# A change to a kernel

A Trainium2 kernel in raw Bass. Each change is traced through the code before it is run; then its result is given, and at the end why.

## The inputs

From the reference program:

~~~python
D_MODEL = 1024
BATCH = 1
SEQ = 512
DEPTH = 1
GRID_W = 64
NA_HEADS = 8
NA_HEAD_DIM = 64
NA_WIDTH = NA_HEADS * NA_HEAD_DIM
NA_KH_MAX = 8
NA_KW = 16
HY_WIDTH = 512
HY_ORDER = 2
HY_SHORT_K = 3
HY_EMB_DIM = 33
HY_FILTER_HIDDEN = 64
HY_FAST_DECAY_PCT = 0.3
HY_SLOW_DECAY_PCT = 1.5
HY_DECAY_TARGET = 1e-2
N_DIR = 2
N_BRANCH = 2
D_FF = 2816
QKV_COLS = 3 * NA_WIDTH
HY_COLS = (HY_ORDER + 1) * HY_WIDTH
GATE_COLS = N_BRANCH * D_MODEL
IN_COLS = QKV_COLS + HY_COLS + GATE_COLS
DN_ALPHA = (2 * DEPTH) ** 0.25
DN_BETA = (8 * DEPTH) ** -0.25
LN_EPS = 1e-5
kernel_name = 'hybrid_na2d_hyena_macaron_deepnorm'
~~~

The reference program's inputs, by name, type and shape:

~~~text
x: float32 [1, 512, 1024]
ln1_g: float32 [1, 1024]
ln1_b: float32 [1, 1024]
ffn1_w1: float32 [1, 1024, 2816]
ffn1_w3: float32 [1, 1024, 2816]
ffn1_w2: float32 [1, 2816, 1024]
w_in: float32 [1, 1024, 5120]
b_gate: float32 [1, 2048]
na_rpb: float32 [1, 8, 15, 31]
hy_short_w: float32 [1, 3, 1536]
hy_short_b: float32 [1, 1536]
hy_filt_w1: float32 [1, 33, 64]
hy_filt_b1: float32 [1, 64]
hy_filt_w2: float32 [1, 64, 64]
hy_filt_b2: float32 [1, 64]
hy_filt_w3: float32 [1, 64, 2048]
hy_filt_b3: float32 [1, 2048]
hy_filt_freq: float32 [1, 64]
hy_bias: float32 [1, 2, 512]
w_pa: float32 [1, 512, 1024]
w_pb: float32 [1, 512, 1024]
w_out: float32 [1, 1024, 1024]
ln2_g: float32 [1, 1024]
ln2_b: float32 [1, 1024]
ffn2_w1: float32 [1, 1024, 2816]
ffn2_w3: float32 [1, 1024, 2816]
ffn2_w2: float32 [1, 2816, 1024]
ln3_g: float32 [1, 1024]
ln3_b: float32 [1, 1024]
~~~

## The kernel

This version passes the check below. Parts that the changes do not touch are left out, as marked.

~~~python
from contextlib import ExitStack
import numpy as np
import concourse.bass as bass
from concourse import mybir
F32 = mybir.dt.float32
F32R = mybir.dt.float32r
ALU = mybir.AluOpType
ACT = mybir.ActivationFunctionType
AX = mybir.AxisListType
P = 128
D_MODEL, SEQ, D_FF = 1024, 512, 2816
GRID_W, KW, KH = 64, 16, 8
ROWS = SEQ // GRID_W
HEADS, HEAD_DIM = 8, 64
HY_WIDTH, HY_ORDER, EMB, HID = 512, 2, 33, 64
# ... lines 16 to 20 left out
CT = HY_WIDTH // P
TT = SEQ // P
# ... lines 23 to 30 left out
U_HYENA, U_Q, U_K, U_V, U_MIX, U_OUT = 0, 3 * CT, 4 * CT, 5 * CT, 6 * CT, 6 * CT + 3 * DT
# ... lines 32 to 34 left out
C_GATE = C_LN + 6 * DT
C_SW = C_GATE + 2 * DT
# ... lines 37 to 41 left out
KEYS = 2 * P
# ... lines 43 to 45 left out
class Steps:
    def __init__(self, eng, sem):
        self.eng, self.sem, self.n, self.turn, self.first = eng, sem, 0, None, 0
    def then(self, ins):
        ins.then_inc(self.sem, 1)
        self.n += 1
        self.eng.wait_ge(self.sem, self.n if self.turn is None else self.turn + self.n)
# ... lines 53 to 58 left out
def build(nc, xT, params, up1, down1, mix_units, up2, down2, ident, dft, feat, filt1, filt2, filt_cols,
          filt3, decay, rpb_seg, na_mask, out):
    with ExitStack() as ctx:
        base = (nc.sbuf_base + 63) // 64 * 64
        KB = 1024
        def at(name, shape, dt, offset):
            return nc.alloc_sbuf_tensor_at(name, shape, dt, offset=base + offset)
# ... lines 66 to 75 left out
        eye = at("eye", [P, P], F32, fixed + 1024)
        u_pad = at("u_pad", [P, SEQ + 2], F32, fixed + 1536)
        kernel_scale = at("kernel_scale", [P, HY_ORDER, CT], F32, fixed + 1536 + 2112)
# ... lines 79 to 82 left out
        R = fixed + 3712 + 576
# ... lines 84 to 100 left out
        z0 = at("z0", [P, CT, SEQ], F32, R)
        z1 = at("z1", [P, CT, SEQ], F32, R + 8 * KB)
        part2 = at("part2", [P, CT, SEQ], F32, R + 16 * KB)
        parts = [z0, z1, part2]
        w_f3 = at("w_f3", [HID + 1, 2 * HY_ORDER * HY_WIDTH], F32, R + 16 * KB)
# ... lines 106 to 112 left out
        zy_hi = at("zy_hi", [P, TT, HY_WIDTH], F32R, R + 80 * KB)
        zy_lo = at("zy_lo", [P, TT, HY_WIDTH], F32R, R + 88 * KB)
        spec_z = at("spec_z", [P, 2, 2, 2, HY_WIDTH], F32, R + 96 * KB)
        tap_pm = [at(f"tap_pm{n}", [P, 2, HY_WIDTH], F32, R + (112, 72)[n] * KB) for n in range(2)]
        tap_sq = [at(f"tap_sq{n}", [P, 2, HY_WIDTH], F32, R + (116, 76)[n] * KB) for n in range(2)]
        energy = at("energy", [P, HY_WIDTH], F32, R + 120 * KB)
# ... lines 119 to 127 stand in the diff
        mask_sb = at("mask_sb", [P, 3, KEYS], F32, R + 72 * KB)
        bias_sb = at("bias_sb", [P, 2, 3, KEYS], F32, R + 16 * KB)
        v_sb = at("v_sb", [P, 4, HEADS * HEAD_DIM], F32, R + 80 * KB)
        ya_hi = at("ya_hi", [P, CT, SEQ], F32R, R + 24 * KB)
        ya_lo = at("ya_lo", [P, CT, SEQ], F32R, R + 32 * KB)
        probs = at("probs", [P, 3, BLOCKS, KEYS], F32, R + 96 * KB)
        probsT = at("probsT", [P, 2, 2 * KEYS], F32, R + 108 * KB)
# ... lines 135 to 141 left out
        ps = [ctx.enter_context(nc.psum_tensor(f"ps{n}", [P, SEQ], F32)) for n in range(8)]
# ... lines 143 to 147 left out
        unit_hi, unit_lo, ring_freed = sem("unit_hi"), sem("unit_lo"), sem("ring_freed")
# ... lines 149 to 162 left out
        proj_freed, pad_ready, conv_ready = sem("proj_freed"), sem("pad_ready"), sem("conv_ready")
# ... lines 164 to 169 left out
        sin_products, spec_made, spec_hi_ready, spec_ready = (
            sem("sin_products"), sem("spec_made"), sem("spec_hi_ready"), sem("spec_ready"))
        inv_mm, inv_ready, gated = sem("inv_mm"), sem("inv_ready"), sem("gated")
        yb_hi_ready, yb_ready = sem("yb_hi_ready"), sem("yb_ready")
        qk_ready, vt_ready, v_mm, v_ready = sem("qk_ready"), sem("vt_ready"), sem("v_mm"), sem("v_ready")
        bias_ready, score_mm, scored, max_ready, exp_ready, prob_ready = (
            sem("bias_ready"), sem("score_mm"), sem("scored"), sem("max_ready"), sem("exp_ready"),
# ... lines 177 to 181 left out
        SHIFT_TILES = 4
        SHIFT_AFTER = (6, 5, 6)
        UNIT0 = {"ffn1": 0, "mix": FFN_UNITS, "ffn2": FFN_UNITS + MIX_UNITS}
        SLOT0 = {"ffn1": 0, "mix": FFN_SLOTS, "ffn2": FFN_SLOTS + MIX_UNITS}
# ... lines 186 to 193 stand in the diff
            for q in range(4):
                if q < 2:
                    sp.dma_start(raw[:, q, 0:UP_W], up1[q]).then_inc(raw_loaded[q], 16)
                sp.dma_start(y[:, 2 * q:2 * q + 2, :], xT[:, 2 * q:2 * q + 2, :]).then_inc(x_loaded[q], 16)
            sp.dma_start(par[:], params).then_inc(small_loaded, 16)
            sp.dma_start(eye[:], ident).then_inc(small_loaded, 16)
# ... lines 200 to 203 left out
            def units(src, width, n, first):
                with sp.Fori(0, n // 2) as i:
                    for s in range(2):
                        sp.wait_ge(unit_lo, i * 2 + (first + s - 1))
                        sp.dma_start(raw[:, s, 0:width], src[i * 2 + s]).then_inc(raw_loaded[s], 16)
            def ffn(up, down, u0):
                skip = 2 if u0 == 0 else 0
                units(up[skip:], UP_W, UP_UNITS - skip, u0 + skip)
                units(down, DOWN_W, DOWN_UNITS, u0 + UP_UNITS)
            ffn(up1, down1, 0)
            u0 = UNIT0["mix"]
            units(mix_units[0:4], UP_W, 4, u0)
            sp.wait_ge(ring_freed, used("ffn1", FFN_SLOTS))
# ... lines 217 to 219 left out
            units(mix_units[4:U_MIX], UP_W, U_MIX - 4, u0 + 4)
# ... lines 221 to 223 left out
            units(mix_units[U_MIX:], UP_W, MIX_UNITS - U_MIX, u0 + U_MIX)
# ... lines 225 to 230 left out
        def _(pool):
            pool.sem_inc(ring_freed, SLOTS)
            def split(slot, width, raw_slot, unit):
# ... lines 234 to 236 left out
                pool.tensor_tensor(lo, raw[:, raw_slot, 0:width], hi.bitcast(F32), ALU.subtract
# ... lines 238 to 246 left out
            def centre(n):
                pool.wait_ge(offset_ready, 2 * n + 1)
                pool.wait_ge(squared, (n + 1) * DT)
                for d in range(DT // 2, DT):
                    pool.tensor_tensor(y[:, d, :], y[:, d, :], mean_left[:], ALU.subtract).then_inc(centred, 1)
# ... lines 252 to 266 left out
            u0 = UNIT0["mix"]
            mix_lo_done = [0]
            def mix_lo(n):
                while mix_lo_done[0] <= n:
                    m = mix_lo_done[0]
                    split(m % SLOTS, UP_W, m % 2, u0 + m)
                    mix_lo_done[0] += 1
# ... lines 274 to 285 left out
            def sin_terms(o, kt):
                zs = spec_z[:, kt, 1]
                if kt == 0:
                    pool.wait_ge(spec_freed, 12 + 4 * o)
                if o or kt:
                    pool.wait_ge(spec_made, 2 * (2 * o + kt))
                pool.tensor_tensor(prod[1][:], zs, spec_k[o][:, kt, 1], ALU.mult).then_inc(sin_products, 1)
                pool.tensor_tensor(zs, zs, spec_k[o][:, kt, 0], ALU.mult).then_inc(sin_products, 1)
            mix_lo(1)
            centre(0)
            mix_lo(3)
# ... lines 297 to 311 stand in the diff
            for h in range(HEADS):
                if h >= 2:
                    pool.wait_ge(scored, 2 * (h - 1))
                pos = 0
                for c0, cols in ((8, 8), (8, 8), (16, 16), (0, 16), (16, 16), (0, 16), (16, 8), (16, 8)):
                    w = ROWS * cols
                    seg = bass.AP(seg_sb[:].tensor, seg_sb[:, h, c0:c0 + 1].offset,
                                  [list(seg_sb[:].ap[0]), [2 * KW - 1, ROWS], [1, cols]])
# ... lines 320 to 324 left out
            up_units(MIX_UNITS - U_MIX - 4, u0 + U_MIX + 4)
# ... lines 326 to 335 left out
        def _(pe):
            def mm3(out_ps, lhs_hi, lhs_lo, rhs_hi, rhs_lo, start, stop, **kw):
                pe.matmul(out_ps, lhs_hi, rhs_hi, start=start, stop=False, **kw)
                pe.matmul(out_ps, lhs_hi, rhs_lo, start=False, stop=False, **kw)
                return pe.matmul(out_ps, lhs_lo, rhs_hi, start=False, stop=stop, **kw)
# ... lines 341 to 343 left out
            def unit_times(slot, out_ps, mov_hi, mov_lo, tiles=DT, first=0, start=True, stop=True):
                for k in range(tiles):
                    w_hi, w_lo = tile_of(slot, k + first)
                    last = mm3(out_ps, w_hi, w_lo, mov_hi(k), mov_lo(k), start and k == 0,
                               stop and k == tiles - 1)
                return last
            x_tile = (lambda k: x_hi[:, k, :], lambda k: x_lo[:, k, :])
            def first_pair(unit0, x_count):
                for k0 in range(0, DT, 2):
                    for s in range(2):
# ... lines 354 to 360 left out
                        if k == DT - 1:
                            last.then_inc(ring_freed, 1)
            def ffn_up(f, unit0, x_count):
                def turn(i, parts_of_turn):
                    for s in parts_of_turn:
# ... lines 366 to 368 left out
                        unit_times(s, ps[s][:], *x_tile).then_inc(ring_freed, 1)
# ... lines 370 to 374 left out
            def ffn_down(f, r0, unit0):
                def out_tile(p, i=0):
                    pe.wait_ge(res_freed, i * 2 + (r0 + p + 1))
                    for half in range(2):
# ... lines 379 to 386 left out
                        last.then_inc(ring_freed, 2)
# ... lines 388 to 415 left out
            u0 = UNIT0["mix"]
            def project(n):
                pe.wait_ge(proj_freed, n + 1)
                pe.wait_ge(unit_lo, u0 + n + 1)
                unit_times(n % SLOTS, ps[n % 2][:], *x_tile).then_inc(ring_freed, 1)
            def filter_tile(n):
# ... lines 422 to 426 left out
                tokens = hid[:, t * P:(t + 1) * P]
                for way in range(2):
                    col = (way * HY_ORDER + o) * HY_WIDTH
# ... lines 430 to 436 stand in the diff
                        if v - v0 >= 2:
                            pe.wait_ge(spec_freed, v - 1)
                        for odd in range(2):
                            for t in range(2):
                                hi, lo = (w[:, 2 * rs + odd, t, kt * P:(kt + 1) * P] for w in (dft_hi, dft_lo))
                                s_hi, s_lo = src(rs, 2 * odd + t)
                                last = mm3(ps[2 + 2 * rs + odd][:], hi, lo, s_hi, s_lo, t == 0, t == 1)
                        last.then_inc(spec_mm, 1)
            taps = lambda rs, t: (taps_hi[:, rs, t, :], taps_lo[:, rs, t, :])
            z_of = lambda rs, t: (zy_hi[:, t, :], zy_lo[:, t, :])
            def energy_sum(o):
                pe.wait_ge(energy_ready, (2 * TT - 1) * (o + 1))
                for c in range(CT):
# ... lines 450 to 457 stand in the diff
                        pe.wait_ge(energy_eps, 1)
                    for c in range(CT):
                        last = pe.transpose(ps[6 + t % 2][:, c * P:(c + 1) * P],
                                            parts[o][:, c, t * P:(t + 1) * P], eye[:])
                    last.then_inc(zt_ready, 1)
            def inverse(o, kt):
                for rs in range(2):
                    pe.wait_ge(spec_ready, 4 * o + 2 * kt + rs + 1)
                    for c in range(CT):
                        cols = slice(c * P, (c + 1) * P)
                        for odd, mat in ((0, 4 + rs), (1, 1 + 2 * rs)):
                            a = 2 * rs + odd
                            first = kt == 0 and odd == 0 and rs == 0
                            last = mm3(ps[2 + c][:, odd * HALF:(odd + 1) * HALF],
                                       zy_hi[:, a, cols], zy_lo[:, a, cols],
                                       dft_hi[:, mat, kt, :], dft_lo[:, mat, kt, :],
                                       first, kt == 1 and rs == 1, skip_group_check=True)
                        if kt == 1 and rs == 1:
                            last.then_inc(inv_ready, 1)
                    if kt == 0:
                        last.then_inc(inv_mm, 1)
            pe.wait_ge(proj_freed, 2)
# ... lines 480 to 485 left out
            for n in range(2, TT):
                project(n)
                filter_tile(n)
# ... lines 489 to 538 stand in the diff
                    else:
                        pe.matmul(bank[:, col:col + P], q, kT[row, h // 2, 3 * P:4 * P], start=True, stop=True)
                        last = pe.matmul(bank[:, col + P:col + KEYS], q, kT[row, h // 2, 0:P],
# ... lines 542 to 544 left out
            def turn_probs(h):
                for j in range(2):
# ... lines 547 to 549 left out
                    for n in range(4):
                        last = pe.transpose(ps[4 + j][:, n * P:(n + 1) * P],
                                            probs[:, h % 3, 2 * j + n // 2, (n % 2) * P:(n % 2 + 1) * P], eye[:])
                    last.then_inc(pt_mm, 1)
            def values(h):
                if h % 2 == 0 and h >= 4:
                    pe.wait_ge(ya_ready, h // 2 - 1)
# ... lines 557 to 575 stand in the diff
            ya_t = (lambda k: ya_hi[:, k, :], lambda k: ya_lo[:, k, :])
            yb_t = (lambda k: yb_hi[:, k, :], lambda k: yb_lo[:, k, :])
            with pe.Fori(0, 2) as i:
                for d in range(4):
                    b0 = 4 - 4 * (d % 2)
                    pe.wait_ge(m_made, i * 4 + (d + 1))
                    for m in range(3):
                        n = 3 * d + m
                        pe.wait_ge(unit_lo, i * 12 + (u0 + U_MIX + n + 1))
                        if m < 2:
                            last = unit_times(n % SLOTS, ps[b0 + m][:], *x_tile)
                        else:
                            pe.wait_ge(ya_ready, CT)
                            pe.wait_ge(yb_ready, CT)
                            unit_times(n % SLOTS, ps[b0 + 2][:], *ya_t, tiles=CT)
                            last = unit_times(n % SLOTS, ps[b0 + 3][:], *yb_t, tiles=CT, first=CT)
                        last.then_inc(ring_freed, 1)
            for d in range(DT):
# ... lines 594 to 602 left out
                last.then_inc(ring_freed, 1)
# ... lines 604 to 610 left out
        def _(act):
            def split_x(pairs):
                for q in pairs:
                    act.wait_ge(x_loaded[q], 16)
                    for d in (2 * q, 2 * q + 1):
                        act.activation(x_hi[:, d, :], y[:, d, :], ACT.Copy).then_inc(x_hi_ready, 1)
            def unit_hi_of(width, slot, raw_slot, nth_load, slots_taken):
                act.wait_ge(raw_loaded[raw_slot], nth_load * 16)
                act.wait_ge(ring_freed, slots_taken)
                act.activation(ring_hi[:, slot * UP_W:slot * UP_W + width], raw[:, raw_slot, 0:width],
                               ACT.Copy).then_inc(unit_hi, 1)
# ... lines 622 to 628 left out
            def mix_hi(n):
                while mix_hi_done[0] <= min(n, MIX_UNITS - 1):
                    up_hi("mix", mix_hi_done[0])
                    mix_hi_done[0] += 1
            def ffn_up(f):
                phase = ("ffn1", "ffn2")[f]
                def tile(j, p, i):
                    act.wait_ge(ring_freed, i * 4 + used(phase, 2 * j + 2))
                    act.activation(act_gate[p], ps[2 * p][:], ACT.Silu).then_inc(gate_ready, 1)
                    act.wait_ge(up_freed, i * 2 + (2 + f * FT + j + 1))
                    act.activation(h_hi[:, i * 2 + j, :], h_prod[p], ACT.Copy).then_inc(h_hi_ready, 1)
# ... lines 640 to 655 left out
            def layer_norm(n, last):
# ... lines 657 to 675 left out
                act.activation(mean_left[:], MEAN[:], ACT.Copy).then_inc(offset_ready, 1)
# ... lines 677 to 699 left out
            act.activation(dft_hi[:], dft_raw[:], ACT.Copy).then_inc(dft_hi_ready, 1)
            act.wait_ge(mean_set, 3)
            def pad_part(n):
                part, c = n // CT, n % CT
                mix_hi(n + AHEAD)
                if n > 8:
                    act.wait_ge(conv_ready, n - 1)
                elif n >= 1:
                    act.wait_ge(conv_ready, n)
                act.wait_ge(ring_freed, used("mix", n + 1))
                act.activation(pad_of(n)[:, 1:SEQ + 1], ps[n % 2][:], ACT.Copy).then_inc(pad_ready, 1)
                act.activation(parts[part][:, c, :].rearrange("p (two s) -> p s two", two=2),
                               ps[n % 2][:].rearrange("p (s two) -> p s two", two=2), ACT.Identity,
                               scale=par[:, C_SW + 3 * CT + n:C_SW + 3 * CT + n + 1],
                               bias=par[:, C_SB + n:C_SB + n + 1]).then_inc(pad_ready, 1)
                act.wait_ge(pad_ready, 2 * n + 2)
                act.sem_inc(proj_freed, 1)
            def by_group(dst, bank):
                act.activation(dst[:, 0:P].rearrange("p (s r w) -> p s r w", s=2, w=8),
                               bank.rearrange("p (r s w) -> p s r w", s=8, w=8)[:, 0:8:7], ACT.Copy)
                return act.activation(dst[:, P:].rearrange("p (g r w) -> p g r w", g=3, w=KW),
                                      bank.rearrange("p (r w) -> p r w", w=GRID_W)[:, :, 8:56].rearrange(
                                          "p r (g w) -> p g r w", w=KW), ACT.Copy)
            def tap_hi(n):
                act.wait_ge(taps_made, n + 1)
                if n == TT:
                    act.wait_ge(spec_mm, 4)
                if n >= 2:
                    act.wait_ge(energy_ready, 2 * (n - 1) - 1 - (n - 2) // TT)
                act.activation(taps_hi[:, :, n % TT, :], tap_pm[n % 2][:], ACT.Copy).then_inc(taps_hi_ready, 1)
                act.activation(tap_sq[n % 2][:], tap_pm[n % 2][:], ACT.Square).then_inc(taps_hi_ready, 1)
            def spec_evac(v0):
                for v in range(v0, v0 + 4):
                    act.wait_ge(spec_mm, v + 1)
# ... lines 734 to 750 stand in the diff
                    act.wait_ge(spec_made, 4 * o + 2 * kt + rs + 1)
                    if kt:
                        act.wait_ge(inv_mm, 2 * o + rs + 1)
                    act.activation(zy_hi[:, 2 * rs:2 * rs + 2, :], spec_z[:, kt, rs], ACT.Copy
                                   ).then_inc(spec_hi_ready, 1)
            def take_qk(n):
                m = n - 3 * CT
                mix_hi(n + AHEAD)
                act.wait_ge(ring_freed, used("mix", n + 1))
                if m < CT:
                    act.activation(qT[:, m, :].rearrange("p (b r w) -> p b r w", r=ROWS, w=KW),
                                   ps[n % 2][:].rearrange("p (r b w) -> p b r w", r=ROWS, w=KW),
                                   ACT.Copy).then_inc(qk_ready, 1)
                else:
# ... lines 765 to 801 stand in the diff
                    last = act.activation(probs[:, h % 3, b, :], probs[:, h % 3, b, :], ACT.Exp,
                                          bias=neg_max[:, h, b:b + 1], accum_out=row_sum[:, h, b:b + 1])
# ... lines 804 to 809 stand in the diff
                    act.wait_ge(pt_mm, 2 * h + j + 1)
                    if h >= 1:
                        act.wait_ge(pv_mm, 2 * (h - 1) + j + 1)
                    act.activation(probsT[:, j, :], ps[4 + j][:], ACT.Copy).then_inc(pt_ready, 1)
                if h + 2 < HEADS:
                    exp_scores(h + 2)
# ... lines 816 to 822 stand in the diff
                act.wait_ge(ring_freed, used("mix", U_MIX + 3 * (d + 1)))
                b0 = 4 - 4 * (d % 2)
                for br, dst in ((0, gate_a), (1, gate_b)):
                    col = C_GATE + br * DT + d
                    last = act.activation(dst[:, d % 2, :], ps[b0 + br][:], ACT.Sigmoid, bias=par[:, col:col + 1])
                last.then_inc(gates_ready, 1)
                act.wait_ge(m_made, 2 + d + 1)
                act.activation(m_hi[:, d, :], gate_a[:, d % 2, :], ACT.Copy).then_inc(m_hi_ready, 1)
            mix_hi(MIX_UNITS - 1)
# ... lines 832 to 835 left out
        def _(dve):
            step = Steps(dve, dve_step)
# ... lines 838 to 841 left out
            dve.sem_inc(up_freed, 2)
            dve.sem_inc(res_freed, 2)
            dve.sem_inc(m_made, 2)
            dve.sem_inc(proj_freed, 2)
            def ffn_up(f):
                with dve.Fori(0, FT // 2) as i:
                    for p in range(2):
# ... lines 849 to 852 left out
                        dve.tensor_tensor(h_lo[:, i * 2 + p, :], h_prod[p], h_hi[:, i * 2 + p, :].bitcast(F32),
                                          ALU.subtract).then_inc(h_ready, 1)
            def residual(r0, scale, phase, slot0, slots):
                n = r0 // RESIDUAL_TILES
                S = SHIFT_AFTER[n]
                for d in range(DT):
                    if d < S:
                        dve.wait_ge(ring_freed, used(phase, slot0 + (d + 1) * slots))
# ... lines 861 to 863 left out
                        step.then(dve.scalar_tensor_tensor(y[:, d, :], x_lo[:, d, :].bitcast(F32), scale,
                                                           y[:, d, :], ALU.mult, ALU.add))
                        if d == 1:
                            step.then(dve.tensor_tensor(y_sum[:], y[:, 0, :], y[:, 1, :], ALU.add))
# ... lines 868 to 873 left out
                    if d == S - 1:
# ... lines 875 to 879 left out
                        for e in range(S):
                            dve.tensor_tensor(y[:, e, :], y[:, e, :], shift[:], ALU.subtract).then_inc(shifted, 1)
# ... lines 882 to 891 left out
                    if d >= S:
                        dve.wait_ge(ring_freed, used(phase, slot0 + (d + 1) * slots))
# ... lines 894 to 901 left out
            def layer_norm(n, eps, last):
# ... lines 903 to 915 left out
                def low(d):
                    dve.wait_ge(x_hi_ready, (n + 1) * DT + d + 1)
                    b = par[:, (2 * n + 1) * DT + d:(2 * n + 1) * DT + d + 1]
                    dve.scalar_tensor_tensor(x_lo[:, d, :], y[:, d, :], b, x_hi[:, d, :].bitcast(F32),
                                             ALU.add, ALU.subtract).then_inc(x_ready, 1)
# ... lines 921 to 941 left out
            for d in range(DT):
                if d == 2:
                    dve.wait_ge(unit_lo, 1)
                    dve.wait_ge(unit_hi, 2)
                    dve.tensor_tensor(ring_lo[:, UP_W:2 * UP_W], raw[:, 1, 0:UP_W],
                                      ring_hi[:, UP_W:2 * UP_W].bitcast(F32), ALU.subtract).then_inc(unit_lo, 1)
# ... lines 948 to 954 left out
            def short_conv(n):
                part, c = n // CT, n % CT
                dst = parts[part][:, c, :].rearrange("p (two s) -> p s two", two=2)
                dve.wait_ge(pad_ready, 2 * n + 2)
                for tap in (0, 2):
                    col = C_SW + tap * 3 * CT + n
                    src = pad_of(n)[:, tap:tap + SEQ].rearrange("p (s two) -> p s two", two=2)
                    last = dve.scalar_tensor_tensor(dst, src, par[:, col:col + 1], dst, ALU.mult, ALU.add)
                    if tap == 0:
                        step.then(last)
                last.then_inc(conv_ready, 1)
            def sum_filters():
                dve.wait_ge(mixer_loaded, 48)
                w = HY_ORDER * HY_WIDTH
                step.then(dve.tensor_tensor(w_f3[:, 0:w], w_f3[:, 0:w], w_f3[:, w:], ALU.add))
                dve.scalar_tensor_tensor(w_f3[:, w:], w_f3[:, w:], -2.0, w_f3[:, 0:w], ALU.mult, ALU.add
                                         ).then_inc(w_f3_ready, 1)
            def tap_tile(n):
                t, pm = n % TT, tap_pm[n % 2]
                dve.wait_ge(filt_mm, n + 1)
                b0 = 2 + 2 * (n % 2)
                if n >= 2:
                    dve.wait_ge(taps_ready, n - 1)
                    dve.wait_ge(taps_hi_ready, 2 * (n - 1))
                dve.tensor_tensor(pm[:, 0, :], decay_sb[:, t, :], ps[b0][:], ALU.mult)
                last = dve.tensor_tensor(pm[:, 1, :], decay_sb[:, t, :], ps[b0 + 1][:], ALU.mult)
                if t == 0:
                    step.then(last)
                    step.then(dve.tensor_tensor(pm[0:1, 0, :], pm[0:1, 0, :], pm[0:1, 1, :], ALU.add))
                    step.then(dve.tensor_scalar(pm[0:1, 1, :], pm[0:1, 0, :], 0.5, None, ALU.mult))
                    last = dve.tensor_scalar(pm[0:1, 0, :], pm[0:1, 0, :], 0.5, None, ALU.mult)
                last.then_inc(taps_made, 1)
            def tap_low(n):
                dve.wait_ge(taps_hi_ready, 2 * n + 1)
                dve.tensor_tensor(taps_lo[:, :, n % TT, :], tap_pm[n % 2][:],
                                  taps_hi[:, :, n % TT, :].bitcast(F32), ALU.subtract).then_inc(taps_ready, 1)
            def kernel_energy():
                dve.wait_ge(energy_mm, 2)
                dve.tensor_scalar(kernel_scale[:].rearrange("p o c -> p (o c)"), ps[7][:, 0:HY_ORDER * CT],
                                  float(D_MODEL / 2 * SEQ ** 2), 1e-12 * SEQ ** 2, ALU.mult, ALU.add
                                  ).then_inc(energy_eps, 1)
            def spec_evac(v0, dst):
                for v in range(v0, v0 + 4):
                    kt, rs = (v - v0) // 2, v % 2
                    dve.wait_ge(spec_half, v + 1)
                    odd = ps[3 + 2 * rs][:]
                    dve.tensor_tensor(dst[:, kt, rs, 0, :], half_spec[:], odd, ALU.add)
                    if rs == 0:
                        last = dve.tensor_tensor(dst[:, kt, rs, 1, :], half_spec[:], odd, ALU.subtract)
                    else:
# ... lines 1005 to 1010 stand in the diff
                    dve.wait_ge(spec_freed, 12 + 4 * o)
                step.then(dve.tensor_tensor(prod[0][:], zr, kr, ALU.mult))
                step.then(dve.tensor_tensor(prod[2][:], zr, ks, ALU.mult))
                for rs, src in ((0, prod[0]), (1, prod[2])):
                    dve.wait_ge(sin_products, 4 * o + 2 * kt + rs + 1)
                    if rs == 0:
# ... lines 1017 to 1031 stand in the diff
                step.then(dve.tensor_scalar(z, z, par[:, col:col + 1], None, ALU.mult))
                dve.wait_ge(inv_ready, o * CT + c + 1)
                step.then(dve.scalar_tensor_tensor(z, ps[2 + c][:], kernel_scale[:, o, c:c + 1], z,
                                                   ALU.mult, ALU.add))
# ... lines 1036 to 1092 stand in the diff
                if h >= 3:
                    dve.wait_ge(pt_mm, 2 * (h - 2))
# ... lines 1095 to 1101 stand in the diff
                dve.tensor_reduce(neg_max[:, h, :], probs[:, h % 3], AX.X, ALU.max, negate=True
                                  ).then_inc(max_ready, 1)
            def softmax_back(h):
                dve.wait_ge(exp_ready, BLOCKS * (h + 1))
                step.then(dve.reciprocal(row_inv[:, h, :], row_sum[:, h, :]))
                for b in range(BLOCKS):
                    last = dve.tensor_scalar(probs[:, h % 3, b, :], probs[:, h % 3, b, :],
                                             row_inv[:, h, b:b + 1], None, ALU.mult)
                    if b % 2:
# ... lines 1111 to 1120 stand in the diff
                if h % 2 == 0 and h >= 2:
                    ya_low(h // 2 - 1)
                if h + 2 < HEADS:
                    softmax_front(h + 2)
            ya_low(CT - 1)
            for d in range(DT):
# ... lines 1127 to 1129 left out
                step.then(dve.tensor_tensor(gate_b[:, s, :], gate_b[:, s, :], ps[b0 + 3][:], ALU.mult))
                dve.tensor_tensor(gate_a[:, s, :], gate_a[:, s, :], gate_b[:, s, :], ALU.add).then_inc(m_made, 1)
                dve.wait_ge(m_hi_ready, d + 1)
                dve.tensor_tensor(m_lo[:, d, :], gate_a[:, s, :], m_hi[:, d, :].bitcast(F32), ALU.subtract
                                  ).then_inc(m_ready, 1)
            residual(RESIDUAL_TILES, ALPHA, "mix", U_OUT, 1)
# ... lines 1136 to 1178 left out
def _col_tiles(w, first, n):
    kt = w.shape[0] // P
# ... lines 1181 to 1240 left out
~~~

## The check

Each version is built for the chip and then run in the instruction-level simulator with its race detector on. The run must end, and the outputs must be finite and agree with the reference within bounds. A version can fail by a data race, a semaphore race, a deadlock, NaN or inf, wrong values, a read of memory that it has not written, or a refusal by the build. The simulator fills memory that was never written with NaN and refuses most reads of bytes that still belong to an earlier tile.

## Change 1, to the kernel above

~~~diff
--- before.py
+++ after.py
@@ -119,9 +119,10 @@
         half_spec = at("half_spec", [P, HY_WIDTH], F32, R + 126 * KB + 64)
         u_pad1 = at("u_pad1", [P, SEQ + 2], F32, R + 124 * KB)
         prod = [at(f"prod{n}", [P, 2, HY_WIDTH], F32, R + (112 + 4 * n) * KB) for n in range(3)]
+        yb = at("yb", [P, CT, SEQ], F32, R + 96 * KB)
         yb_hi = at("yb_hi", [P, CT, SEQ], F32R, R + 112 * KB)
         yb_lo = at("yb_lo", [P, CT, SEQ], F32R, R + 120 * KB)
-        vT = at("vT", [P, CT, SEQ], F32, R + 88 * KB)
+        vT = at("vT", [P, CT, SEQ], F32, R)
         qT = at("qT", [P, CT, SEQ], F32, R + 48 * KB)
         kT = at("kT", [P, CT, SEQ], F32, R + 56 * KB)
         seg_sb = at("seg_sb", [P, HEADS, SEG], F32, R + 64 * KB)
@@ -186,8 +187,12 @@
         def pad_of(n):
             return u_pad1 if n >= 8 and n % 2 == 0 else u_pad
         AHEAD = 3
+        V_BANK = (0, 6, 7, 1)
         def used(phase, slots):
             return SLOTS + SLOT0[phase] + slots
+        FILL = (((8,), (9,), (10, 11), (12, 13), (14,)),
+                ((15,), (16,), (17, 18), (19, 20), (21,)))
+        assert [n for o in FILL for part in o for n in part] == list(range(2 * CT, 6 * CT - 2))
         block = ctx.enter_context(nc.Block())
         @block.sync
         def _(sp):
@@ -297,15 +302,15 @@
             pool.wait_ge(mixer_loaded, 48)
             pool.wait_ge(dft_hi_ready, 1)
             pool.tensor_tensor(dft_lo[:], dft_raw[:], dft_hi[:].bitcast(F32), ALU.subtract).then_inc(dft_ready, 1)
-            for n in range(2 * TT):
-                mix_lo(AHEAD + (n if n <= TT else (n + TT) // 2))
+            for n, units in enumerate((1, 1, 2, 3, TT + 1, TT + 1, TT + 2, TT + 2)):
+                mix_lo(AHEAD + units)
                 energy_tile(n)
-            mix_lo(AHEAD + TT + 2)
+            mix_lo(AHEAD + FILL[0][2][0])
             for o in range(HY_ORDER):
                 sin_terms(o, 0)
-                mix_lo((12, 17)[o])
+                mix_lo(AHEAD + FILL[o][2][1])
                 sin_terms(o, 1)
-                mix_lo((15, 19)[o])
+                mix_lo(AHEAD + (FILL[1][2][0] if o == 0 else 6 * CT - 3))
             mix_lo(U_MIX + 3)
             pool.wait_ge(na_loaded, 32)
             pool.wait_ge(gated, 2 * CT)
@@ -430,7 +435,7 @@
                     last = pe.matmul(ps[2 + 2 * (n % 2) + way][:], tokens, w_f3[:, col:col + HY_WIDTH],
                                      start=True, stop=True)
                 last.then_inc(filt_mm, 1)
-            def spectrum(v0, src, kinds):
+            def spectrum(v0, src):
                 for kt in range(2):
                     for rs in range(2):
                         v = v0 + 2 * kt + rs
@@ -450,8 +455,8 @@
                     last = pe.matmul(ps[7][:, o * CT + c:o * CT + c + 1], energy[:, c * P:(c + 1) * P], mean_of[:, 0:1],
                                      start=True, stop=True)
                 last.then_inc(energy_mm, 1)
-            def turn_z(o):
-                for t in range(TT):
+            def turn_z(o, tiles):
+                for t in tiles:
                     if t >= 2:
                         pe.wait_ge(z_ready, o * TT + t - 1)
                     if o == 0 and t == 1:
@@ -489,50 +494,44 @@
             project(TT)
             pe.wait_ge(dft_ready, 1)
             pe.wait_ge(taps_ready, TT)
-            spectrum(0, taps, 2)
+            spectrum(0, taps)
             energy_sum(0)
+            project(TT + 1)
             filter_tile(TT)
             filter_tile(TT + 1)
-            project(TT + 1)
+            project(TT + 2)
             filter_tile(TT + 2)
             filter_tile(TT + 3)
-            project(TT + 2)
+            project(TT + 3)
             pe.wait_ge(conv_ready, CT)
             pe.wait_ge(taps_ready, 2 * TT)
-            spectrum(4, taps, 2)
+            spectrum(4, taps)
             energy_sum(1)
-            FILL = (((7, 8, 9), (10,), (11,)), ((12, 13, 14), (15,), (16, 17, 18, 19)))
+            def fill(o, part):
+                for n in FILL[o][part]:
+                    project(n)
             for o in range(HY_ORDER):
                 if o:
                     pe.wait_ge(gated, CT)
-                turn_z(o)
+                turn_z(o, (0, 1))
+                fill(o, 0)
+                turn_z(o, (2, 3))
+                fill(o, 1)
                 pe.wait_ge(z_ready, (o + 1) * TT)
-                spectrum(8 + 4 * o, z_of, 1)
-                for n in FILL[o][0]:
-                    project(n)
+                spectrum(8 + 4 * o, z_of)
+                fill(o, 2)
                 pe.wait_ge(spec_freed, 12 + 4 * o)
                 inverse(o, 0)
-                for n in FILL[o][1]:
-                    project(n)
+                fill(o, 3)
                 inverse(o, 1)
-                for n in FILL[o][2]:
-                    project(n)
-            for n in range(5 * CT, 6 * CT):
-                project(n)
-            for g in range(TT):
-                pe.wait_ge(vt_ready, CT)
-                if g >= 2:
-                    pe.wait_ge(v_ready, g - 1)
-                for c in range(CT):
-                    last = pe.transpose(ps[6 + g % 2][:, c * P:(c + 1) * P], vT[:, c, g * P:(g + 1) * P], eye[:])
-                last.then_inc(v_mm, 1)
+                fill(o, 4)
             def score(h):
                 if h >= 2:
                     pe.wait_ge(scored, 2 * (h - 1))
                 row = slice((h % 2) * HEAD_DIM, (h % 2 + 1) * HEAD_DIM)
                 for b in range(BLOCKS):
                     q = qT[row, h // 2, b * P:(b + 1) * P]
-                    bank, col = ps[2 * (h % 2) + b // 2], (b % 2) * KEYS
+                    bank, col = ps[(6, 2)[h % 2] + b // 2], (b % 2) * KEYS
                     if b < 3:
                         last = pe.matmul(bank[:, col:col + KEYS], q, kT[row, h // 2, b * P:(b + 2) * P],
                                          start=True, stop=True)
@@ -557,19 +556,30 @@
                 for b in range(BLOCKS):
                     if b % 2 == 0:
                         pe.wait_ge(pt_ready, 2 * h + b // 2 + 1)
-                    out_ps = ps[6 + (h // 2) % 2][(h % 2) * HEAD_DIM:(h % 2 + 1) * HEAD_DIM, b * P:(b + 1) * P]
+                    out_ps = ps[(h // 2) % 2][(h % 2) * HEAD_DIM:(h % 2 + 1) * HEAD_DIM, b * P:(b + 1) * P]
                     for n in range(2):
                         col = (b % 2) * KEYS + n * P
                         last = pe.matmul(out_ps, v_sb[:, (b + n) % 4, h * HEAD_DIM:(h + 1) * HEAD_DIM],
                                          probsT[:, b // 2, col:col + P], start=n == 0, stop=n == 1)
                     if b % 2:
                         last.then_inc(pv_mm, 1)
-            pe.wait_ge(v_ready, 4)
-            pe.wait_ge(qk_ready, 2 * CT)
+            pe.wait_ge(qk_ready, CT + 1)
             score(0)
+            project(6 * CT - 2)
+            project(6 * CT - 1)
+            pe.wait_ge(gated, 2 * CT)
             score(1)
+            pe.wait_ge(vt_ready, CT)
+            pe.wait_ge(scored, 2)
+            pe.wait_ge(proj_freed, 6 * CT + 2)
+            for g in range(TT):
+                for c in range(CT):
+                    last = pe.transpose(ps[V_BANK[g]][:, c * P:(c + 1) * P], vT[:, c, g * P:(g + 1) * P], eye[:])
+                last.then_inc(v_mm, 1)
             for h in range(HEADS):
                 turn_probs(h)
+                if h == 0:
+                    pe.wait_ge(v_ready, TT)
                 if h + 2 < HEADS:
                     score(h + 2)
                 values(h)
@@ -734,17 +744,22 @@
                     if v >= 1:
                         act.wait_ge(spec_freed, v)
                     act.activation(half_spec[:], ps[2 + 2 * (v % 2)][:], ACT.Copy).then_inc(spec_half, 1)
-            for n in range(TT):
+            for n in (0, 1):
+                pad_part(n)
+            for n in (0, 1):
+                tap_hi(n)
+            for n in (2, 3):
                 pad_part(n)
                 tap_hi(n)
             pad_part(TT)
             spec_evac(0)
+            pad_part(TT + 1)
             tap_hi(TT)
             tap_hi(TT + 1)
-            pad_part(TT + 1)
+            pad_part(TT + 2)
             tap_hi(TT + 2)
             tap_hi(TT + 3)
-            pad_part(TT + 2)
+            pad_part(TT + 3)
             spec_evac(4)
             def product_hi(o, kt):
                 for rs in range(2):
@@ -765,37 +780,37 @@
                     by_group(kT[:, m - CT, :], ps[n % 2][:]).then_inc(qk_ready, 1)
                 act.wait_ge(qk_ready, m + 1)
                 act.sem_inc(proj_freed, 1)
-            for o in range(HY_ORDER):
-                for t in range(TT):
+            def take_v(n):
+                c = n - 5 * CT
+                mix_hi(n + AHEAD)
+                act.wait_ge(ring_freed, used("mix", n + 1))
+                by_group(vT[:, c, :], ps[n % 2][:]).then_inc(vt_ready, 1)
+                act.wait_ge(vt_ready, c + 1)
+                act.sem_inc(proj_freed, 1)
+            def take(n):
+                (pad_part if n < 3 * CT else take_qk if n < 5 * CT else take_v)(n)
+            def z_hi(o, tiles):
+                for t in tiles:
                     act.wait_ge(zt_ready, o * TT + t + 1)
                     act.activation(zy_hi[:, t, :], ps[6 + t % 2][:], ACT.Copy).then_inc(z_hi_ready, 1)
+            for o in range(HY_ORDER):
+                z_hi(o, (0, 1))
+                take(FILL[o][0][0])
+                z_hi(o, (2, 3))
                 if o == 0:
                     act.wait_ge(energy_eps, 1)
                     act.activation(kernel_scale[:], kernel_scale[:], ACT.Sqrt).then_inc(energy_std, 1)
+                take(FILL[o][1][0])
                 spec_evac(8 + 4 * o)
-                take = pad_part if o == 0 else take_qk
-                n0 = (7, 12)[o]
-                take(n0)
+                take(FILL[o][2][0])
                 product_hi(o, 0)
-                take(n0 + 1)
-                take(n0 + 2)
+                take(FILL[o][2][1])
                 product_hi(o, 1)
-                for n in range(n0 + 3, (12, 20)[o]):
+                for n in FILL[o][3] + FILL[o][4]:
                     take(n)
             for c in range(CT):
                 act.wait_ge(gated, CT + c + 1)
-                act.activation(yb_hi[:, c, :], z0[:, c, :], ACT.Copy).then_inc(yb_hi_ready, 1)
-            for n in range(CT):
-                bank, vt = ps[n % 2][:], vT[:, n, :]
-                mix_hi(U_V + n + AHEAD)
-                act.wait_ge(ring_freed, used("mix", U_V + n + 1))
-                by_group(vt, bank).then_inc(vt_ready, 1)
-                act.wait_ge(vt_ready, n + 1)
-                act.sem_inc(proj_freed, 1)
-            mix_hi(U_MIX + 3)
-            for g in range(TT):
-                act.wait_ge(v_mm, g + 1)
-                act.activation(v_sb[:, g, :], ps[6 + g % 2][:], ACT.Copy).then_inc(v_ready, 1)
+                act.activation(yb_hi[:, c, :], yb[:, c, :], ACT.Copy).then_inc(yb_hi_ready, 1)
             def exp_scores(h):
                 act.wait_ge(max_ready, h + 1)
                 for b in range(BLOCKS):
@@ -804,6 +819,12 @@
                     last.then_inc(exp_ready, 1)
             by_block = lambda t, c: t[:, c, :].rearrange("p (r b w) -> p b r w", b=BLOCKS, w=KW)
             exp_scores(0)
+            take(6 * CT - 2)
+            take(6 * CT - 1)
+            mix_hi(U_MIX + 3)
+            for g in range(TT):
+                act.wait_ge(v_mm, g + 1)
+                act.activation(v_sb[:, g, :], ps[V_BANK[g]][:], ACT.Copy).then_inc(v_ready, 1)
             exp_scores(1)
             for h in range(HEADS):
                 for j in range(2):
@@ -816,7 +837,7 @@
                 if h % 2:
                     c = h // 2
                     act.wait_ge(pv_mm, 2 * (h + 1))
-                    act.activation(by_block(ya_hi, c), ps[6 + c % 2][:].rearrange(
+                    act.activation(by_block(ya_hi, c), ps[c % 2][:].rearrange(
                         "p (b r w) -> p b r w", b=BLOCKS, w=KW), ACT.Copy).then_inc(ya_hi_ready, 1)
             for d in range(DT):
                 mix_hi(U_MIX + 3 * d + 2 + AHEAD)
@@ -1005,6 +1026,11 @@
                         last = dve.tensor_tensor(dst[:, kt, rs, 1, :], odd, half_spec[:], ALU.subtract)
                     last.then_inc(spec_freed, 1)
             def product(o, kt):
+                def low(rs):
+                    dve.wait_ge(spec_hi_ready, 4 * o + 2 * kt + rs + 1)
+                    part = slice(2 * rs, 2 * rs + 2)
+                    dve.tensor_tensor(zy_lo[:, part, :], spec_z[:, kt, rs], zy_hi[:, part, :].bitcast(F32),
+                                      ALU.subtract).then_inc(spec_ready, 1)
                 zr, zs = spec_z[:, kt, 0], spec_z[:, kt, 1]
                 kr, ks = spec_k[o][:, kt, 0], spec_k[o][:, kt, 1]
                 if kt == 0:
@@ -1017,15 +1043,13 @@
                         step.then(dve.tensor_tensor(prod[0][:], prod[0][:], prod[1][:], ALU.subtract))
                     else:
                         step.then(dve.tensor_tensor(prod[2][:], prod[2][:], zs, ALU.add))
+                    if rs == 1:
+                        low(0)
                     for odd in range(2):
                         op = ALU.add if odd == rs else ALU.subtract
                         last = dve.tensor_tensor(spec_z[:, kt, rs, odd, :], src[:, 0, :], src[:, 1, :], op)
                     last.then_inc(spec_made, 1)
-                for rs in range(2):
-                    dve.wait_ge(spec_hi_ready, 4 * o + 2 * kt + rs + 1)
-                    part = slice(2 * rs, 2 * rs + 2)
-                    dve.tensor_tensor(zy_lo[:, part, :], spec_z[:, kt, rs], zy_hi[:, part, :].bitcast(F32),
-                                      ALU.subtract).then_inc(spec_ready, 1)
+                low(1)
             def gate(o, c):
                 z = parts[o][:, c, :]
                 col = C_HB + o * CT + c
@@ -1036,57 +1060,60 @@
                 if o == 0:
                     dve.tensor_tensor(z1[:, c, :], z, z1[:, c, :], ALU.mult).then_inc(gated, 1)
                 else:
-                    last = dve.tensor_tensor(z0[:, c, :].rearrange("p (s two) -> p two s", two=2),
+                    last = dve.tensor_tensor(yb[:, c, :].rearrange("p (s two) -> p two s", two=2),
                                              z.rearrange("p (two s) -> p two s", two=2),
                                              part2[:, c, :].rearrange("p (two s) -> p two s", two=2), ALU.mult)
                     last.then_inc(gated, 1)
             sum_filters()
-            for n in range(TT):
+            for n in (0, 1):
                 short_conv(n)
                 tap_tile(n)
-                if n:
-                    tap_low(n - 1)
-            tap_low(TT - 1)
+            for n in (0, 1):
+                tap_low(n)
+            for n in (2, 3):
+                short_conv(n)
+                tap_tile(n)
+                tap_low(n)
             short_conv(TT)
             spec_evac(0, spec_k[0])
-            for n in (TT, TT + 1, TT + 2, TT + 3):
-                if n == TT + 2:
-                    short_conv(TT + 1)
-                tap_tile(n)
-                if n > TT:
-                    tap_low(n - 1)
-            tap_low(2 * TT - 1)
+            short_conv(TT + 1)
+            tap_tile(TT)
+            tap_tile(TT + 1)
+            tap_low(TT)
+            tap_low(TT + 1)
             short_conv(TT + 2)
+            tap_tile(TT + 2)
+            tap_tile(TT + 3)
+            dve.memset(u_pad1[:, 0:1], 0.0)
+            step.then(dve.memset(u_pad1[:, SEQ + 1:SEQ + 2], 0.0))
+            tap_low(TT + 2)
+            tap_low(TT + 3)
+            short_conv(TT + 3)
             dve.wait_ge(energy_ready, HY_ORDER * (2 * TT - 1))
             spec_evac(4, spec_k[1])
             kernel_energy()
-            for o in range(HY_ORDER):
-                for t in range(TT):
+            def z_low(o, tiles):
+                for t in tiles:
                     dve.wait_ge(z_hi_ready, o * TT + t + 1)
                     dve.tensor_tensor(zy_lo[:, t, :], ps[6 + t % 2][:], zy_hi[:, t, :].bitcast(F32),
                                       ALU.subtract).then_inc(z_ready, 1)
+            for o in range(HY_ORDER):
+                z_low(o, (0, 1))
                 if o == 0:
+                    short_conv(8)
+                z_low(o, (2, 3))
+                if o == 0:
+                    short_conv(9)
                     dve.wait_ge(energy_std, 1)
                     step.then(dve.reciprocal(kernel_scale[:], kernel_scale[:]))
-                    dve.memset(u_pad1[:, 0:1], 0.0)
-                    step.then(dve.memset(u_pad1[:, SEQ + 1:SEQ + 2], 0.0))
                 spec_evac(8 + 4 * o, spec_z)
                 product(o, 0)
-                if o == 0:
-                    short_conv(7)
-                    short_conv(8)
                 product(o, 1)
                 if o == 0:
-                    short_conv(9)
                     short_conv(10)
+                    short_conv(11)
                 for c in range(CT):
                     gate(o, c)
-                if o == 0:
-                    short_conv(11)
-            for c in range(CT):
-                dve.wait_ge(yb_hi_ready, c + 1)
-                dve.tensor_tensor(yb_lo[:, c, :], z0[:, c, :], yb_hi[:, c, :].bitcast(F32), ALU.subtract
-                                  ).then_inc(yb_ready, 1)
             by_block = lambda t, c: t[:, c, :].rearrange("p (r b w) -> p b r w", b=BLOCKS, w=KW)
             def softmax_front(h):
                 dve.wait_ge(bias_ready, h + 1)
@@ -1095,7 +1122,7 @@
                 for j in range(2):
                     dve.wait_ge(score_mm, 2 * h + j + 1)
                     dve.scalar_tensor_tensor(probs[:, h % 3, 2 * j:2 * j + 2, :].rearrange("p a k -> p (a k)"),
-                                             ps[2 * (h % 2) + j][:], HEAD_DIM ** -0.5,
+                                             ps[(6, 2)[h % 2] + j][:], HEAD_DIM ** -0.5,
                                              bias_sb[:, h % 2, j:j + 2, :].rearrange("p a k -> p (a k)"),
                                              ALU.mult, ALU.add).then_inc(scored, 1)
                 dve.wait_ge(scored, 2 * h + 2)
@@ -1111,10 +1138,14 @@
                         last.then_inc(prob_ready, 1)
             def ya_low(c):
                 dve.wait_ge(ya_hi_ready, c + 1)
-                dve.tensor_tensor(by_block(ya_lo, c), ps[6 + c % 2][:].rearrange(
+                dve.tensor_tensor(by_block(ya_lo, c), ps[c % 2][:].rearrange(
                     "p (b r w) -> p b r w", b=BLOCKS, w=KW), by_block(ya_hi, c).bitcast(F32),
                     ALU.subtract).then_inc(ya_ready, 1)
             softmax_front(0)
+            for c in range(CT):
+                dve.wait_ge(yb_hi_ready, c + 1)
+                dve.tensor_tensor(yb_lo[:, c, :], yb[:, c, :], yb_hi[:, c, :].bitcast(F32), ALU.subtract
+                                  ).then_inc(yb_ready, 1)
             softmax_front(1)
             for h in range(HEADS):
                 softmax_back(h)
~~~

### Trace

1. The hunks in order.
- `yb` is new at R+96 KB. `vT` moves from R+88 KB to R.
- `V_BANK` and `FILL` are added.
- Pool: new `mix_lo` counts around `energy_tile` and `sin_terms`.
- PE: `turn_z` takes tiles, projections are spread over `FILL`, scores move to banks 6/7 and 2/3, values to banks 0/1. The V transposes come after `score(1)`.
- ACT: pads and taps are regrouped, with `take_v`, `z_hi` and `take`. `yb_hi` reads `yb`. `take(22)`, `take(23)`, `mix_hi(U_MIX + 3)` and the `v_sb` copies follow `exp_scores(0)`.
- DVE: `low(rs)` moves inside `product`, `gate(1)` writes `yb`, convolutions and taps are reordered, the `u_pad1` memsets come earlier, and `yb_lo` follows `softmax_front(0)`.

2. Units. CT = TT = 4, so `U_MIX = 6 * CT` = 24. PE projects 0 to 7, then `FILL` 8 to 21, then 22 and 23. ACT follows with `pad_part` 0 to 7, `take` 8 to 21, then 22 and 23. `project(n)` waits `proj_freed >= n + 1`; DVE supplies 2 at the start, so parts 0 to n-2 must be taken. For n = 23 that is 24, meaning takes 0 to 21. Bank n % 2 is free in time.

3. `vT` over `z0`. Who still reads `z0` when `take_v(20)` writes it? `gate(0, c)` is the last reader. PE passes `pe.wait_ge(gated, CT)` before the o = 1 fills, and ACT waits `ring_freed` for projection 20. Ordered. `gate(1)` no longer writes `z0`, so `vT` survives.

4. `low(0)` at kt = 1 writes `zy_lo[:, 0:2]`. Could `inverse(o, 0)` still be reading it? `low` waits `spec_hi_ready`, and ACT's matching copy waits `inv_mm >= 2 * o + 1`, which PE raises after the rs = 0 matmuls. For rs = 1 the count is 2o + 2. Closed by the `inv_mm` wait.

5. Early pool counts against ACT.
- `energy_tile(0)` follows `mix_lo(4)`; ACT has `mix_hi(4)` from `pad_part(1)`, before `tap_hi(0)`.
- n = 2: `mix_lo(5)`, from `pad_part(2)`.
- n = 3: `mix_lo(6)`, from `pad_part(3)`.
- n = 4: `mix_lo(8)`, from `pad_part(5)`, before `tap_hi(4)`.
- n = 6: `mix_lo(9)`, from `pad_part(6)`.
No cycle here.

6. Middle pool counts. `mix_lo(13)` precedes `sin_terms(0, 0)`; ACT reaches `mix_hi(13)` in `take(10)`, before `product_hi(0, 0)`. `pad_part(10)` waits `conv_ready >= 9`, and DVE has done convolutions 0 to 9 before `product`. `mix_lo(14)` is met by `take(11)`, whose wait of 10 is also met by convolutions 0 to 9. For o = 1, `mix_lo(20)` needs `take(17)` and `mix_lo(21)` needs `take(18)`, each placed before the corresponding `product_hi`. These close.

7. `tap_tile(2)` waits `taps_ready >= 1` and `taps_hi_ready >= 2`; DVE has run `tap_low(0)` and `tap_low(1)` by then, and ACT `tap_hi(0)` and `tap_hi(1)` after `pad_part(1)`. `tap_hi(2)` waits for energy of tile 0 only. No circular wait. The earlier occupants of R+124 KB, where `u_pad1` is cleared sooner, are partly in left-out lines.

8. Last pool counts. After `sin_terms(1, 1)` the pool runs `mix_lo(AHEAD + 21)` = `mix_lo(24)`; ACT reaches `mix_hi(24)` in `take(21)`. Then comes the unchanged `mix_lo(U_MIX + 3)` = `mix_lo(27)`, and only after it `na_loaded`, `gated` and the head loop that builds the bias. Which ACT instructions supply units 25, 26 and 27? `take(22)` calls `mix_hi(25)`, `take(23)` calls `mix_hi(26)`, and `mix_hi(U_MIX + 3)` gives 27. In the changed ACT program all three follow `exp_scores(0)`.

9. What `exp_scores(0)` needs: `act.wait_ge(max_ready, 1)`. DVE raises it at the end of `softmax_front(0)`, which opens with `dve.wait_ge(bias_ready, 1)`. The bias for h = 0 is built in the pool's head loop, behind `mix_lo(27)`. The pool's `split` reads `hi.bitcast(F32)`, the ring slot that ACT's `unit_hi_of` writes with `.then_inc(unit_hi, 1)`. Its wait sits in left-out lines, but the subtraction needs that value, and step 5's pacing rests on the same dependence.

10. Is there a way round the cycle? ACT waits for `max_ready`, DVE for `bias_ready`, and pool for `unit_hi` of unit 25, which ACT issues later on its own queue. The Trainium skill's PSUM page states that the ScalarE queue is strict FIFO, so `take(22)` cannot overtake. PE can run `score(0)` and `project(22)`, but neither raises `unit_hi`. In the old order ACT ran the V copies and `mix_hi(U_MIX + 3)` before `exp_scores(0)`, so the pool was free. The removed block carried that supply.

11. The new `yb` against `probs`. `probs` is 3·4·256·4 = 12 KB at R+96 to R+108, and `yb` is 8 KB at R+96 to R+104. `softmax_front(0)` writes `probs[:, 0]`, 4 KB at R+96, over `yb[:, 0:2]`. DVE reads `yb` for `yb_lo` only afterwards, and no printed wait on `yb_hi_ready` stands before the write. That would be a race with ACT's copy plus low-part reads of overwritten bytes. The write lies behind the `bias_ready` wait, however, so it is never reached.

12. Score banks: `score(0)` uses 6/7, whose z reads are covered by PE's wait `z_ready >= 8`. `score(1)` uses 2/3 after `gated >= 8`. The V transposes wait `scored >= 2` and `proj_freed >= 26`, so banks 6, 7, 0 and 1 are free. Order holds there.

13. Ranking: the three-engine cycle of steps 8 to 10 holds on every schedule and stops the run before the `yb`/`probs` overlap can execute. The forecast is a hang with ACT in `exp_scores(0)`, DVE in `softmax_front(0)` and the pool in `mix_lo(27)`. The overlap is the second fault.

Verdict before the run: it deadlocks (chance of passing: 3 in 100).

### Result

The version deadlocked.

~~~text
DeadlockException: Deadlock detected!
simulate(): machine quiescent with 16 timeline(s) still parked — deadlock:
  Core 0: ACT waits for DVE, DVE waits for PL, PL waits for ACT.
  The program has branches, so an instruction said to be still to come may never run.
  Core 0: ACT is stuck at I-4280 (Activation, kernel.py:817): max_ready (Sem180) is 0 and must be >= 1. DVE I-5255 (TensorReduce, kernel.py:1129) would add 1, but comes 3 instructions after I-5250, where DVE is stuck; 7 more instructions would add to it.
  Core 0: DVE is stuck at I-5250 (EventSemaphore, just before kernel.py:1124): bias_ready (Sem177) is 0 and must be >= 1. PL I-553 (TensorTensor, kernel.py:327) would add 1, b
~~~

## Trying a fix

Steps 8 to 10: `max_ready` and `bias_ready` at 0 are the ACT and DVE links; the message is cut at PL. Units 25 to 27 must precede `exp_scores(0)`. Step 11: `yb_lo` must finish before `softmax_front(0)` overwrites `yb`; reordering mends both.

~~~diff
--- before.py
+++ after.py
@@ -819,8 +819,8 @@
                     last.then_inc(exp_ready, 1)
             by_block = lambda t, c: t[:, c, :].rearrange("p (r b w) -> p b r w", b=BLOCKS, w=KW)
-            exp_scores(0)
             take(6 * CT - 2)
             take(6 * CT - 1)
             mix_hi(U_MIX + 3)
+            exp_scores(0)
             for g in range(TT):
                 act.wait_ge(v_mm, g + 1)
@@ -1142,9 +1142,10 @@
                     "p (b r w) -> p b r w", b=BLOCKS, w=KW), by_block(ya_hi, c).bitcast(F32),
                     ALU.subtract).then_inc(ya_ready, 1)
-            softmax_front(0)
             for c in range(CT):
                 dve.wait_ge(yb_hi_ready, c + 1)
                 dve.tensor_tensor(yb_lo[:, c, :], yb[:, c, :], yb_hi[:, c, :].bitcast(F32), ALU.subtract
                                   ).then_inc(yb_ready, 1)
+            dve.wait_ge(yb_ready, CT)
+            softmax_front(0)
             softmax_front(1)
             for h in range(HEADS):
~~~

PE issues `project(22)` and `project(23)` after `score(0)`, which needs no softmax result, so ACT can supply unit 27 and free the pool. The V copies stay behind `exp_scores(0)`, since their transposes wait for `scored`. `yb_hi` needs only `gated`, so the earlier `yb_lo` adds no cycle, and the `yb_ready` wait covers reads before `probs` is written. Left-out waits and aliases in the first-run attention part remain the risk. Chance of passing: 85 in 100.

The patched version passed the check.

The run confirms cycle and overlap cured together, in the simulator, not on a chip; neither hunk ran alone. "must precede `exp_scores(0)`" is too strong: by the printed lines pool heads 0 and 1 wait for no `scored`, so their bias could be built before `mix_lo(27)`; that order rests on left-out lines of the head loop and of the loads behind `na_loaded`. "since their transposes wait for `scored`" is no reason: DVE raises `scored` before `max_ready`. Given up: the head-0 exponentials ahead of `take(22)`, and head-0 scores ahead of `yb_lo`, though only `yb[:, 0:2]` lies under them.

## Why change 1 failed

The deciding rule is that each queue runs its waits in program order, so an increment placed behind a wait cannot help to satisfy that wait. The kernel before the change had the same pool line, protected because ACT ran `mix_hi` up to 27 before `exp_scores(0)`. A chip would hang too: the waits are real semaphores, and the Trainium skill's page on debugging hangs lists an unsatisfiable set of waits as a cause.

The trace in hindsight. The forecast was right. Steps 8 to 10 decided it, and they hold. Step 9 leaned on the left-out pool wait, and step 7 on the left-out energy tile and the occupants at R+124 KB. The message names the three-engine cycle, though the detail of the pool's own wait is cut off; the passing run reports no fault at R+124 KB, but does not show which wait covers it. Step 11's second fault never ran by itself. Its low-part reads of overwritten bytes would follow if only the ACT hunk were applied, but its race with ACT's copy would not: ACT supplies unit 27 behind the `yb_hi` copies on its in-order queue, and the pool's `mix_lo(27)`, which needs that unit, stands before the bias that DVE waits for. The patched version lacks it, since the `yb_lo` loop, which also waits for ACT's `yb_hi_ready`, and `dve.wait_ge(yb_ready, CT)` now stand before `softmax_front(0)`.

To carry over. When work that feeds another engine is moved behind a wait on the same queue, follow that wait back through every engine and compare how many units each one demands with how many have been supplied by then. When a new buffer shares bytes with a later one, find the wait that covers its last reader on every engine.
